# A change to a kernel

A Trainium2 kernel in Tile. Each change is traced through the code before it is run; then its result is given, and at the end why.

## The inputs

From the reference program:

~~~python
D_MODEL = 1024
BATCH = 1
SEQ = 256
DEPTH = 2
GRID_W = 64
EPS = 1e-6
NA_HEADS = 8
NA_HEAD_DIM = 64
NA_WIN_R = 8
NA_WIN_C = 16
NA_QCOLS = 16
NA_KCOLS = 2 * NA_WIN_C
GLA_HEADS = 4
GLA_DK = 64
GLA_DV = 128
GLA_GATE_RANK = 16
GLA_GATE_TAU = 16.0
GLA_CHUNK = 64
MLA_HEADS = 4
MLA_Q_RANK = 256
MLA_KV_RANK = 256
MLA_NOPE = 128
MLA_ROPE = 64
MLA_V = 128
MLA_QBLOCK = 128
ROPE_THETA = 10000.0
D_FF = 2816
N_BRANCH = 3
NA_W = NA_HEADS * NA_HEAD_DIM
GLA_QK_W = GLA_HEADS * GLA_DK
GLA_V_W = GLA_HEADS * GLA_DV
MLA_QK_HEAD = MLA_NOPE + MLA_ROPE
MLA_V_W = MLA_HEADS * MLA_V
IN_SPLITS = (NA_W, NA_W, NA_W,
             GLA_QK_W, GLA_QK_W, GLA_V_W, GLA_V_W, GLA_GATE_RANK, GLA_GATE_RANK,
             MLA_Q_RANK, MLA_KV_RANK, MLA_ROPE,
             N_BRANCH * D_MODEL)
D_IN = 6752
kernel_name = "hybrid_na_gla_mla_macaron_encoder"
~~~

The reference program's inputs, by name, type and shape:

~~~text
x: float32 [1, 256, 1024]
ffn1_norm: float32 [2, 1024]
ffn1_w1: float32 [2, 1024, 2816]
ffn1_w3: float32 [2, 1024, 2816]
ffn1_w2: float32 [2, 2816, 1024]
mix_norm: float32 [2, 1024]
w_in: float32 [2, 1024, 6752]
na_q_norm: float32 [2, 64]
na_k_norm: float32 [2, 64]
na_rpb: float32 [2, 8, 15, 31]
gla_gf_up: float32 [2, 16, 256]
gla_gf_bias: float32 [2, 256]
gla_gb_up: float32 [2, 16, 256]
gla_gb_bias: float32 [2, 256]
gla_out_norm: float32 [2, 128]
mla_cq_norm: float32 [2, 256]
mla_ckv_norm: float32 [2, 256]
mla_w_uq: float32 [2, 256, 768]
mla_w_ukv: float32 [2, 256, 1024]
mla_q_norm: float32 [2, 192]
mla_k_norm: float32 [2, 192]
w_br_na: float32 [2, 512, 1024]
w_br_gla: float32 [2, 512, 1024]
w_br_mla: float32 [2, 512, 1024]
w_out: float32 [2, 1024, 1024]
ffn2_norm: float32 [2, 1024]
ffn2_w1: float32 [2, 1024, 2816]
ffn2_w3: float32 [2, 1024, 2816]
ffn2_w2: float32 [2, 2816, 1024]
~~~

## The kernel

This version passes the check below. Parts that the changes do not touch are left out, as marked.

~~~python
import numpy as np
import concourse.bass as bass
import concourse.tile as tile
from concourse import mybir
F32 = mybir.dt.float32
F32R = mybir.dt.float32r
BF = mybir.dt.bfloat16
I32 = mybir.dt.int32
AF = mybir.ActivationFunctionType
ALU = mybir.AluOpType
AX = mybir.AxisListType
DEPTH = 2
D = 1024
SEQ = 256
DFF = 2816
NCH = DFF // 256
NB = DFF // 128
EPS = 1e-6
GATE0 = 416
GATEN = 408
SPLIT_AHEAD = 2
RAW_BUFS = 3
HL_BUFS = 4
S2_BUFS = 31
FIRST_R = 2
ROW = {}
# ... lines 27 to 30 left out
ROWN = _o
COL = {"naq": 0, "nak": 1, "gf": 2, "gb": 4}
COLN = 6
class Task:
    def __init__(self, gen, wait):
        self.gen, self.wait, self.done = gen, wait, False
def body(tc, T):
# ... lines 38 to 40 left out
    with ctx:
        ctx.enter_context(tc.manual_schedule())
        cst = ctx.enter_context(tc.tile_pool(name="cst", bufs=1))
        wp = ctx.enter_context(tc.tile_pool(name="wp", bufs=1))
        sp = ctx.enter_context(tc.tile_pool(name="sp", bufs=1))
        sm = ctx.enter_context(tc.tile_pool(name="sm", bufs=1))
        pp = ctx.enter_context(tc.tile_pool(name="pp", bufs=1, space=bass.MemoryType.PSUM))
        PE, ACT, DVE, POOL = nc.tensor, nc.scalar, nc.vector, nc.gpsimd
        def s2(shape=(128, 512), dt=F32):
            return sp.tile(list(shape), dt, name="s2", tag="s2", bufs=S2_BUFS)
        def small(n, dt=F32, tag="sm", bufs=24):
            return sm.tile([128, n], dt, name=tag, tag=tag, bufs=bufs)
        def bank(tag, bufs):
            return pp.tile([128, 512], F32, name=tag, tag=tag, bufs=bufs)
        acc_t = lambda: bank("acc", 4)
        tr_t = lambda: bank("ta", 4)
        at_t = lambda: bank("ta", 4)
        units = []
        for l in range(DEPTH):
            W = T["layers"][l]
            for c in range(NB):
                units.append((W["f1_w13"][c], 2048))
            for u in range(NCH):
                units.append((W["f1_w2"][u], 2048))
            def add(nm):
                for kh in range(2):
                    units.append((W["in_" + nm][kh], 2048))
            add("m")
            add("gr")
            add("r")
            units.append((W["uq"], 1536))
            add("nv")
            add("nq")
            units.append((W["ukv"], 2048))
            add("gv")
            add("nk")
            for j in range(2):
                units.append((W["in_qk"][j], 2048))
# ... lines 79 to 93 left out
        NU = len(units)
        raws, hls = {}, {}
        st = {"dma": 0, "hi": 0, "lo": 0, "next": 0}
        def dma_to(i):
            while st["dma"] <= min(i, NU - 1):
                j = st["dma"]
                ap, F = units[j]
                r = wp.tile([128, 2048], F32, name="raw", tag="raw", bufs=RAW_BUFS)
                if j == 0:
                    for q in range(4):
                        nc.sync.dma_start(out=r[:, q * 512:q * 512 + 512], in_=ap[:, q * 512:q * 512 + 512])
                else:
                    nc.sync.dma_start(out=r[:, :F], in_=ap)
                raws[j] = r
                st["dma"] += 1
        def half(p):
            j, h = divmod(p, 2)
            F = units[j][1]
            return j, h, slice(h * F // 2, (h + 1) * F // 2)
        def emit_hi():
            j, h, sl = half(st["hi"])
            dma_to(j)
            if h == 0:
                hls[j] = wp.tile([128, 2, 2048], F32R, name="hl", tag="hl", bufs=HL_BUFS)
            ACT.activation(out=hls[j][:, 0, sl], in_=raws[j][:, sl], func=AF.Copy)
            st["hi"] += 1
        def emit_lo():
            j, h, sl = half(st["lo"])
            hl, r = hls[j], raws[j]
            DVE.tensor_tensor(out=hl[:, 1, sl], in0=r[:, sl], in1=hl[:, 0, sl].bitcast(F32), op=ALU.subtract)
            st["lo"] += 1
            if h == 1:
                del raws[j]
                dma_to(j + RAW_BUFS)
        def split_to(n):
            n = min(n, 2 * NU)
            while st["lo"] < n:
                if st["hi"] == st["lo"]:
                    emit_hi()
                emit_lo()
        def unit():
            i = st["next"]
            st["next"] += 1
            split_to(2 * i + 3)
            return hls[i]
        def fill():
            lim = 2 * min(st["next"] + SPLIT_AHEAD, NU)
            while st["lo"] < st["hi"]:
                emit_lo()
            for _ in range(2 if st["hi"] < lim - 1 else 1):
                if st["hi"] < lim:
                    emit_hi()
        tasks = []
        def step(tk):
            try:
                tk.wait = next(tk.gen) or 1
            except StopIteration:
                tk.done = True
                tasks.remove(tk)
        def tick(fill_last=False):
            if not fill_last:
                fill()
            for tk in list(tasks):
                if tk.done:
                    continue
                tk.wait -= 1
                if tk.wait <= 0:
                    step(tk)
            if fill_last:
                fill()
        def spawn(gen, wait=1):
            tk = Task(gen, wait)
            tasks.append(tk)
            return tk
        def finish(tk):
            while not tk.done:
                step(tk)
        x = cst.tile([128, 2, D], F32, name="x")
        idt = cst.tile([128, 128], F32, name="idt")
        xT = cst.tile([128, 2, 2, 8, 128], F32R, name="xT")
        gates = cst.tile([128, 2, 2048], F32, name="gates")
        rope = cst.tile([128, 2, 2, 64], F32, name="rope")
        am = cst.tile([128, 64], I32, name="am")
        aT = [cst.tile([128, 2, 2, 128], F32, name=f"aT{t}") for t in range(2)]
        gcol = cst.tile([128, 8], F32, name="gcol")
        mhalf = cst.tile([128, 16], F32, name="mhalf")
        ones = cst.tile([128, 1], F32, name="ones")
        zT = cst.tile([32, 2, 256], F32R, name="zT")
        def load_consts():
            nc.gpsimd.dma_start(out=rope, in_=T["rope"])
            nc.gpsimd.dma_start(out=am, in_=T["am"])
            for t in range(2):
                POOL.memset(aT[t], 0.0)
        def load_gain(ap):
            g = small(8, tag="gain", bufs=2)
            nc.gpsimd.dma_start(out=g, in_=ap)
            return g
        params = {}
        def load_params(l):
            W = T["layers"][l]
            row = sp.tile([128, ROWN], F32, name="row", tag="row", bufs=1)
            nc.gpsimd.dma_start(out=row, in_=W["row"].partition_broadcast(128))
            col = sp.tile([128, COLN], F32, name="col", tag="col", bufs=2)
            nc.gpsimd.dma_start(out=col, in_=W["col"])
            gup = sp.tile([32, 512], F32, name="gup", tag="gup", bufs=1)
            nc.gpsimd.dma_start(out=gup, in_=W["gup"])
            params[l] = (row, col, gup)
        def junk(n):
            return sp.tile([128, 512], BF, name="junk", tag="junk", bufs=1)[:, :n]
        def rsqrt(ss, n, count, t=None):
            if t is None:
                DVE.tensor_scalar(ss[:, :n], ss[:, :n], 1.0 / count, EPS, op0=ALU.mult, op1=ALU.add)
            else:
                DVE.tensor_scalar(ss[:, :n], ss[:, :n], rs_sq[t, count], EPS, op0=ALU.mult, op1=ALU.add)
            r = small(n)
            POOL.tensor_tensor(out=r[:, :n], in0=ss[:, :n], in1=mhalf[:, :n], op=ALU.pow)
            if t is not None:
                DVE.tensor_scalar(r[:, :n], r[:, :n], rs_x[t], None, op0=ALU.mult)
            return r
        def split_bank(ps, hi, lo, n=512):
            ACT.activation(out=hi, in_=ps, func=AF.Copy)
            DVE.tensor_tensor(out=lo, in0=ps, in1=hi.bitcast(F32), op=ALU.subtract)
        rs_x = {}
        rs_sq, rs_b, ss_x = {}, {}, {}
        def xdst(t, h):
            return [xT[:, t, w, 4 * h:4 * h + 4, :].rearrange("p k n -> p (k n)") for w in range(2)]
        def norm_task(t, h, G):
            sl = slice(h * 512, h * 512 + 512)
# ... lines 222 to 227 left out
            for k in range(4):
                kk = 4 * h + k
                ACT.activation(out=xT[:, t, 0, kk, :], in_=ps[:, k * 128:(k + 1) * 128], func=AF.Copy,
                               scale=G[:, kk:kk + 1])
            for k in range(4):
                kk = 4 * h + k
                DVE.scalar_tensor_tensor(out=xT[:, t, 1, kk, :], in0=ps[:, k * 128:(k + 1) * 128],
                                         scalar=G[:, kk:kk + 1], in1=xT[:, t, 0, kk, :].bitcast(F32),
                                         op0=ALU.mult, op1=ALU.subtract)
            ACT.activation(out=junk(512), in_=x[:, t, sl], func=AF.Square, accum_out=ss_x[t][:, h:h + 1])
# ... lines 238 to 240 left out
        def rs_task(t):
            ss = ss_x[t]
            DVE.tensor_tensor(out=ss[:, 0:1], in0=ss[:, 0:1], in1=ss[:, 1:2], op=ALU.add)
            r = rs_x[t] = small(1)
            DVE.tensor_scalar(ss[:, 1:2], ss[:, 0:1], 1.0 / D, EPS, op0=ALU.mult, op1=ALU.add)
            POOL.tensor_tensor(out=r, in0=ss[:, 1:2], in1=mhalf[:, 0:1], op=ALU.pow)
            yield 1
            for count in (64, 256):
                q = rs_sq[t, count] = small(1)
                DVE.tensor_scalar(q, r, r, 1.0 / count, op0=ALU.mult, op1=ALU.mult)
        def rs_ready():
            for t in range(2):
                finish(rs_tk[t])
        def rs_bcast():
            rs_ready()
            ps = tr_t()
            for t in range(2):
                PE.transpose(ps[:, t * 128:t * 128 + 128], rs_x[t].to_broadcast([128, 128]), idt)
            o = rs_b["x"] = sp.tile([128, 256], F32, name="rsb", tag="rsb", bufs=1)
            ACT.activation(out=o, in_=ps[:, :256], func=AF.Copy)
        def start_first():
            POOL.memset(mhalf, -0.5)
            POOL.memset(ones, 1.0)
            ACT.activation(out=junk(1), in_=ones, func=AF.Copy)
            nc.scalar.dma_start(out=gcol, in_=T["gcol"])
            nc.gpsimd.dma_start(out=idt, in_=T["ident"])
            xr = [s2((128, 2, 256)) for _ in range(4)]
            for j in range(2):
                raws[j] = wp.tile([128, 2048], F32, name="raw", tag="raw", bufs=RAW_BUFS)
            for q in range(4):
                sl = slice(q * 512, q * 512 + 512)
                nc.sync.dma_start(out=xr[q], in_=T["xT"][:, 2 * q:2 * q + 2, :])
                nc.sync.dma_start(out=raws[0][:, sl], in_=units[0][0][:, sl])
            for p in range(2):
# ... lines 275 to 277 left out
            hl = hls[0] = wp.tile([128, 2, 2048], F32R, name="hl", tag="hl", bufs=HL_BUFS)
# ... lines 279 to 282 left out
            def part(acc, hl, ks, b):
                o = acc[b][:, :256].rearrange("p (t n) -> p t n", t=2)
                for k in ks:
                    a = k * 256 + b * 128
                    mm(o, hl[:, 0, a:a + 128], xT[:, :, 0, k, :], k == 0, False)
                    mm(o, hl[:, 0, a:a + 128], xT[:, :, 1, k, :], False, False)
                    mm(o, hl[:, 1, a:a + 128], xT[:, :, 0, k, :], False, k == 7)
            accs = [[at_t(), at_t()], [acc_t(), acc_t()]]
            raw0 = raws[0]
            for q in range(4):
                sl = slice(q * 512, q * 512 + 512)
                ks = (2 * q, 2 * q + 1)
                for k in ks:
                    ACT.activation(out=xT[:, :, 0, k, :], in_=xr[q][:, k % 2, :].rearrange("p (t n) -> p t n", t=2),
                                   func=AF.Copy, scale=gcol[:, k:k + 1])
                ACT.activation(out=hl[:, 0, sl], in_=raw0[:, sl], func=AF.Copy)
                for k in ks:
                    DVE.scalar_tensor_tensor(out=xT[:, :, 1, k, :],
                                             in0=xr[q][:, k % 2, :].rearrange("p (t n) -> p t n", t=2),
                                             scalar=gcol[:, k:k + 1], in1=xT[:, :, 0, k, :].bitcast(F32),
                                             op0=ALU.mult, op1=ALU.subtract)
                DVE.tensor_tensor(out=hl[:, 1, sl], in0=raw0[:, sl], in1=hl[:, 0, sl].bitcast(F32), op=ALU.subtract)
                for b in range(2):
                    part(accs[0], hl, ks, b)
            st["next"] = 2
            for p in range(2):
                split_to(3 + p)
                for b in range(2):
                    part(accs[1], hls[1], range(4 * p, 4 * p + 4), b)
                if p == 0:
                    split_to(4)
            split_to(6)
            for t in range(2):
                ss_x[t] = small(2)
                for h in range(2):
                    ACT.activation(out=junk(512), in_=x[:, t, h * 512:h * 512 + 512], func=AF.Square,
                                   accum_out=ss_x[t][:, h:h + 1])
            for t in range(2):
                rs_tk[t] = run(rs_task(t))
                step(rs_tk[t])
            return accs
        def X(hl, k, t):
            return xT[:, t, hl, k, :]
        def mm(out, lhsT, rhs, start, stop):
            PE.matmul(out=out, lhsT=lhsT, rhs=rhs, start=start, stop=stop, skip_group_check=True)
        def burst(acc, lh, hl, ks, t, N, start, stop, k0=0):
            n = len(ks)
            for i, k in enumerate(ks):
                a, b = (i + k0) * N, (i + k0 + 1) * N
                mm(acc, lh(0, k, t), hl[:, 0, a:b], start and i == 0, False)
                mm(acc, lh(0, k, t), hl[:, 1, a:b], False, False)
                mm(acc, lh(1, k, t), hl[:, 0, a:b], False, stop and i == n - 1)
        def run(g):
            return spawn(g)
        def drain(f, t, acc):
            g = f(t, acc)
            if g is None:
                return None
            return run(g)
        def dense8(N, evac, pre=None, between=None):
            tks = []
            if pre is not None:
                ua, ub = unit(), unit()
                for t in range(2):
                    for h in range(2):
                        finish(pre[t, h])
                    acc = acc_t()
                    burst(acc[:, :N], X, ua, range(4), t, N, True, False)
                    tick(t == 0)
                    burst(acc[:, :N], X, ub, range(4, 8), t, N, False, True)
                    tks.append(drain(evac, t, acc))
                    tick()
                return tks
            accs = [acc_t(), acc_t()]
            for kh in range(2):
                u = unit()
                for t in range(2):
                    if kh == 0 and between:
                        between(t)
                    burst(accs[t][:, :N], X, u, range(4 * kh, 4 * kh + 4), t, N, kh == 0, kh == 1)
                    if kh:
                        tks.append(drain(evac, t, accs[t]))
                    tick()
            return tks
        def wide_out(first, lhs, nu, done):
            accs = {}
            hold = []
            for u in range(nu):
                hl = unit()
                if u >= nu - 2:
                    hold.append((u, hl))
                    continue
                for t in range(2):
                    if u == 0:
                        accs[t] = (acc_t(), acc_t())
                    wide_burst(accs[t], lhs, u, hl, t, u == 0, False)
                    tick()
            for t in range(2):
                for h in range(2):
                    for u, hl in hold:
                        for kk in range(2):
                            a = kk * 1024 + h * 512
                            mm(accs[t][h], lhs(0, u, kk, t), hl[:, 0, a:a + 512], False, False)
                            mm(accs[t][h], lhs(0, u, kk, t), hl[:, 1, a:a + 512], False, False)
                            mm(accs[t][h], lhs(1, u, kk, t), hl[:, 0, a:a + 512], False, u == nu - 1 and kk == 1)
                    done(t, h, accs[t][h])
                    tick(True)
        def wide_burst(acc, lhs, u, hl, t, start, stop):
            for kk in range(2):
                s, e = start and kk == 0, stop and kk == 1
                for w in range(2):
                    for h in range(2):
                        mm(acc[h], lhs(0, u, kk, t), hl[:, w, kk * 1024 + h * 512:kk * 1024 + h * 512 + 512],
                           s and w == 0, False)
                for h in range(2):
                    mm(acc[h], lhs(1, u, kk, t), hl[:, 0, kk * 1024 + h * 512:kk * 1024 + h * 512 + 512], False, e)
        def ffn(norms, after, prefetch, first=None, out=None):
            uT = {}
            def tform(i, hl, t):
                acc = acc_t()
                burst(acc[:, :256], X, hl, range(8), t, 256, True, True)
                s = s2((128, 128))
                if not rs_tk[t].done and t not in rs_x:
                    step(rs_tk[t])
                ACT.activation(out=s, in_=acc[:, :128], func=AF.Silu, scale=rs_x[t])
                DVE.scalar_tensor_tensor(out=s, in0=acc[:, 128:256], scalar=rs_x[t], in1=s,
                                         op0=ALU.mult, op1=ALU.mult)
                return s
            def tr_task(us):
                ps = tr_t().rearrange("p (k t n) -> p k t n", k=2, t=2)
                for t in range(2):
                    for i in range(2):
                        PE.transpose(ps[:, i, t, :], us[i, t], idt)
                for i in range(2):
                    o = uT[i] = s2((128, 2, 256), F32R)
                    split_bank(ps[:, i].rearrange("p t n -> p (t n)"), o[:, 0, :], o[:, 1, :])
                return
                yield
            def fdrain(i, a, b=None):
                g = s2((128, 2, 256))
                rb = rs_b["x"]
                if b is None:
                    DVE.tensor_tensor(out=g, in0=a, in1=rb[:, None, :].to_broadcast([128, 2, 256]), op=ALU.mult)
                else:
                    DVE.tensor_tensor(out=g[:, 0, :], in0=a, in1=rb, op=ALU.mult)
                    DVE.tensor_tensor(out=g[:, 1, :], in0=b, in1=rb, op=ALU.mult)
                ACT.activation(out=g[:, 0, :], in_=g[:, 0, :], func=AF.Silu)
                yield 1
                DVE.tensor_tensor(out=g[:, 0, :], in0=g[:, 0, :], in1=g[:, 1, :], op=ALU.mult)
                o = uT[i] = s2((128, 2, 256), F32R)
                ACT.activation(out=o[:, 0, :], in_=g[:, 0, :], func=AF.Copy)
                yield 1
                DVE.tensor_tensor(out=o[:, 1, :], in0=g[:, 0, :], in1=o[:, 0, :].bitcast(F32), op=ALU.subtract)
            def fform(i):
                hl = unit()
                acc = acc_t().rearrange("p (b n) -> p b n", b=2)
                for b in range(2):
                    o = acc[:, b, :].rearrange("p (t n) -> p t n", t=2)
                    for k in range(8):
                        a = k * 256 + b * 128
                        mm(o, hl[:, 0, a:a + 128], xT[:, :, 0, k, :], k == 0, False)
                        mm(o, hl[:, 0, a:a + 128], xT[:, :, 1, k, :], False, False)
                        mm(o, hl[:, 1, a:a + 128], xT[:, :, 0, k, :], False, k == 7)
                    if b == 0:
                        tick()
                if i == (FIRST_R if first is not None else 2):
                    rs_bcast()
                    if first is not None:
                        for j in range(2):
                            drains[j] = run(fdrain(j, first[j][0][:, :256], first[j][1][:, :256]))
                        for j, a in held:
                            drains[j] = run(fdrain(j, a))
                if "x" in rs_b:
                    drains[i] = run(fdrain(i, acc))
                else:
                    held.append((i, acc))
                tick()
            us, drains, held = {}, {}, []
            if first is None:
                h2 = [unit(), unit()]
                for t in range(2):
                    finish(norms[t, 0])
                    finish(norms[t, 1])
                    for i in range(2):
                        us[i, t] = tform(i, h2[i], t)
                        tick(t == 0)
                utr = spawn(tr_task(us), 2)
            for i in range(2, NB):
                fform(i)
                if i == 4:
                    prefetch()
                    if first is not None:
                        load_consts()
                    if first is None:
                        finish(utr)
            def lhs(hl, u, kk, t):
                if 2 * u + kk in drains:
                    finish(drains.pop(2 * u + kk))
                return uT[2 * u + kk][:, hl, t * 128:t * 128 + 128]
            def done(t, h, acc):
                w = 512 if out is None else 256
                for a in range(0, 512, w):
                    sl = slice(h * 512 + a, h * 512 + a + w)
                    DVE.scalar_tensor_tensor(out=x[:, t, sl], in0=acc[:, a:a + w], scalar=0.5, in1=x[:, t, sl],
                                             op0=ALU.mult, op1=ALU.add)
                    if out is not None:
                        nc.sync.dma_start(out=out[t * 128:(t + 1) * 128, sl], in_=x[:, t, sl])
                if out is None:
                    after(t, h)
            wide_out(True, lhs, NCH, done)
        def mixer(l, norms, after, prefetch):
            W = T["layers"][l]
            row, col, gup = params.pop(l)
            R = {k: row[:, a:b] for k, (a, b) in ROW.items()}
            gqk_na = small(1)
            DVE.scalar_tensor_tensor(out=gqk_na, in0=col[:, 0:1], scalar=0.125, in1=col[:, 1:2],
                                     op0=ALU.mult, op1=ALU.mult)
            sg, cn, rl, nqk, nav, gvt, ssr = {}, {}, {}, {}, {}, {}, {}
            def pow_(ss, n):
                r = small(n)
                POOL.tensor_tensor(out=r[:, :n], in0=ss[:, :n], in1=mhalf[:, :n], op=ALU.pow)
                return r
            def mean(ss, n, count, t=None):
                DVE.tensor_scalar(ss[:, :n], ss[:, :n], 1.0 / count if t is None else rs_sq[t, count], EPS,
                                  op0=ALU.mult, op1=ALU.add)
            def ev_gr(t, acc):
                s = sg[t] = s2()
                ACT.activation(out=s, in_=acc, func=AF.Silu, scale=rs_x[t])
                POOL.tensor_tensor(out=s.rearrange("p (h v) -> p h v", h=4),
                                   in0=s.rearrange("p (h v) -> p h v", h=4),
                                   in1=R["gn"][:, None, :].to_broadcast([128, 4, 128]), op=ALU.mult)
            def ev_m(t, acc):
                ss = small(2)
                for j in range(2):
                    ACT.activation(out=junk(256), in_=acc[:, j * 256:j * 256 + 256], func=AF.Square,
                                   accum_out=ss[:, j:j + 1])
                mean(ss, 2, 256, t)
                r = pow_(ss, 2)
                yield 1
                DVE.tensor_scalar(r, r, rs_x[t], None, op0=ALU.mult)
                c = cn[t] = s2()
                for j, nm in enumerate(("cq", "ckv")):
                    sl = slice(j * 256, j * 256 + 256)
                    DVE.scalar_tensor_tensor(out=c[:, sl], in0=acc[:, sl], scalar=r[:, j:j + 1], in1=R[nm],
                                             op0=ALU.mult, op1=ALU.mult)
            cT = {}
            def c_task(deps):
                for d in deps:
                    finish(d)
                yield 1
                for j in range(2):
                    ps = tr_t().rearrange("p (k t n) -> p k t n", k=2, t=2)
                    for t in range(2):
                        for k in range(2):
                            PE.transpose(ps[:, k, t, :], cn[t][:, j * 256 + k * 128:j * 256 + k * 128 + 128], idt)
                    hi, lo = s2(dt=F32R), s2(dt=F32R)
                    split_bank(ps.rearrange("p k t n -> p (k t n)"), hi, lo)
                    cT[j] = (hi, lo)
                    yield 1
            def ev_r(t, acc):
                r = rl[t] = small(96, tag="rl", bufs=2)
                DVE.tensor_scalar(r, acc[:, :96], rs_x[t], None, op0=ALU.mult)
                ACT.activation(out=gates[:, t, :GATE0], in_=acc[:, 96:512], func=AF.Copy, scale=rs_x[t])
                ssr[t] = small(1)
                ACT.activation(out=junk(64), in_=r[:, :64], func=AF.Square, accum_out=ssr[t])
            def ev_g(g):
                def f(t, acc):
                    a = GATE0 + g * GATEN
                    ACT.activation(out=gates[:, t, a:a + GATEN], in_=acc[:, :GATEN], func=AF.Copy, scale=rs_x[t])
                return f
            def ev_nqk(nm):
                def f(t, acc):
                    sq = s2()
                    ACT.activation(out=sq, in_=acc, func=AF.Square)
                    ss = small(8)
                    DVE.tensor_reduce(out=ss, in_=sq.rearrange("p (h d) -> p h d", h=8), axis=AX.X, op=ALU.add)
                    mean(ss, 8, 64, t)
                    r = pow_(ss, 8)
                    yield 1
                    DVE.tensor_scalar(r, r, rs_x[t], None, op0=ALU.mult)
                    o = nqk[nm, t] = s2()
                    DVE.tensor_tensor(out=o.rearrange("p (h d) -> p h d", h=8),
                                      in0=acc.rearrange("p (h d) -> p h d", h=8),
                                      in1=r[:, :, None].to_broadcast([128, 8, 64]), op=ALU.mult)
                return f
            def ev_copy(dst):
                def f(t, acc):
                    dst[t] = s2()
                    ACT.activation(out=dst[t], in_=acc, func=AF.Copy, scale=rs_x[t])
                return f
            def ev_v(t, acc):
                v = s2()
                ACT.activation(out=v, in_=acc, func=AF.Copy, scale=rs_x[t])
                yield 3
                for j in range(4):
                    if t == 0:
                        nav[j] = s2()
                    k0 = min(max(16 * j - 8, 0), 32)
                    for r in range(2):
                        nc.sync.dma_start(out=nav[j][64 * t + 32 * r:64 * t + 32 * r + 32, :],
                                            in_=v[64 * r + k0:64 * r + k0 + 32, :])
            yT = {}
            def normalise(P, sums):
                rs = small(2)
                DVE.reciprocal(rs, sums)
                for t in range(2):
                    (POOL if t else DVE).tensor_scalar(P[:, t, :], P[:, t, :], rs[:, t:t + 1], None, op0=ALU.mult)
            def p_trans(P):
                ps = tr_t().rearrange("p (b t n) -> p b t n", b=2, t=2)
                for t in range(2):
                    for b in range(2):
                        PE.transpose(ps[:, b, t, :], P[:, t, b * 128:b * 128 + 128], idt)
                hi, lo = s2((128, 2, 256), F32R), s2((128, 2, 256), F32R)
                split_bank(ps.rearrange("p b t n -> p b (t n)"), hi, lo)
                return hi, lo
            def ysplit(ps, key, j):
                hi, lo = s2(dt=F32R), s2(dt=F32R)
                split_bank(ps, hi, lo)
                yT[key, j] = (hi, lo)
            def four(src, base):
                ps = tr_t().rearrange("p (k t n) -> p k t n", k=2, t=2)
                for t in range(2):
                    for k in range(2):
                        a = base + k * 128
                        PE.transpose(ps[:, k, t, :], src[t][:, a:a + 128], idt)
                return ps.rearrange("p k t n -> p k (t n)")
            naT = {}
            def na_tr(nm, deps):
# ... lines 611 to 613 left out
                for j in range(2):
                    ps = four([nqk[nm, 0], nqk[nm, 1]], j * 256)
                    o = naT[nm, j] = s2((128, 2, 256))
                    if nm == "q":
                        ACT.activation(out=o.rearrange("p k (c r) -> p k r c", r=4),
                                       in_=ps.rearrange("p k (r c) -> p k r c", r=4), func=AF.Copy, scale=gqk_na)
                    else:
                        DVE.tensor_copy(o, ps)
                    yield 1
            def na_chain(deps):
# ... lines 624 to 626 left out
                def bias_load(p):
                    if p < 4:
                        bias[p] = s2((128, 2, 2, 128))
                        nc.sync.dma_start(out=bias[p], in_=W["bias"][p])
# ... lines 631 to 633 left out
                for i in range(4 + 2):
                    if i < 4:
                        bias_load(i + 1)
                        q, k = naT["q", i // 2], naT["k", i // 2]
                        ps = [at_t()[:, :256].rearrange("p (g n) -> p g n", g=2) for _ in range(2)]
                        for g in range(2):
                            for s in range(2):
# ... lines 641 to 648 left out
                        P = s2((128, 2, 2, 128))
                        Ps[i], sums[i] = P, sm_
                        b = bias.pop(i)
                        for s in range(2):
                            for g in range(2):
                                DVE.tensor_tensor_reduce(out=P[:, s, g, :], in0=ps[s][:, g, :], in1=b[:, s, g, :],
                                                         scale=1.0, scalar=-3.0e38, op0=ALU.add, op1=ALU.max,
                                                         accum_out=m[:, 2 * s + g:2 * s + g + 1])
                        DVE.tensor_scalar(m, m, -1.0, None, op0=ALU.mult)
# ... lines 658 to 663 left out
                    if i >= 2:
                        p = i - 2
                        ps = at_t()
                        PT = PTs.pop(p)
                        for j in range(4):
# ... lines 669 to 678 left out
                    if i < 4:
                        rs = small(4)
                        DVE.reciprocal(rs, sums[i])
                        P4 = Ps[i].rearrange("p s g n -> p (s g) n")
                        POOL.tensor_tensor(out=P4, in0=P4, in1=rs[:, :, None].to_broadcast([128, 4, 128]), op=ALU.mult)
                    if 1 <= i < 5:
                        P = Ps.pop(i - 1)
# ... lines 686 to 689 left out
                        PT = PTs[i - 1] = s2((128, 2, 2, 128))
                        if i % 2:
                            ACT.activation(out=PT, in_=ps, func=AF.Copy)
                        else:
                            DVE.tensor_copy(PT, ps)
                    yield 1
# ... lines 696 to 713 left out
            def ev_ukv(t, accs):
                ss = small(4)
                for h in range(4):
                    a = accs[h // 2]
                    ACT.activation(out=junk(128), in_=a[:, (h % 2) * 256:(h % 2) * 256 + 128], func=AF.Square,
                                   accum_out=ss[:, h:h + 1])
                DVE.tensor_scalar(ss, ss, ssr[t], None, op0=ALU.add)
                mean(ss, 4, 192)
                r = pow_(ss, 4)
                mv[t] = s2(dt=F32R), s2(dt=F32R)
                for j in range(2):
                    v = accs[j].rearrange("p (h n) -> p h n", h=2)[:, :, 128:]
                    vh, vl = (a.rearrange("p (h n) -> p h n", h=4)[:, 2 * j:2 * j + 2, :] for a in mv[t])
                    ACT.activation(out=vh, in_=v, func=AF.Copy)
                    DVE.tensor_tensor(out=vl, in0=v, in1=vh.bitcast(F32), op=ALU.subtract)
                yield 1
# ... lines 730 to 736 left out
            def up_proj(j, N, ev, tks):
                hl = unit()
                def go(t):
                    accs = [at_t(), at_t()]
                    for c in range(2):
                        acc = accs[c]
# ... lines 743 to 753 left out
            def mla_chain(deps):
# ... lines 755 to 757 left out
                for t in range(2):
# ... lines 759 to 761 left out
                    sn = rope[:, t, 1, :]
                    POOL.tensor_tensor(out=tm[:, :, :32], in0=r8[:, :, 32:],
                                       in1=sn[:, None, :32].to_broadcast([128, 8, 32]), op=ALU.mult)
                    POOL.tensor_tensor(out=tm[:, :, 32:], in0=r8[:, :, :32],
                                       in1=sn[:, None, 32:].to_broadcast([128, 8, 32]), op=ALU.mult)
                yield 1
                for j in range(2):
# ... lines 769 to 772 left out
                    if j == 0:
                        for t in range(2):
                            r8, cosb = mr[t], rope[:, t, 0, None, :].to_broadcast([128, 8, 64])
                            DVE.tensor_tensor(out=r8, in0=r8, in1=cosb, op=ALU.mult)
                            DVE.tensor_tensor(out=r8, in0=r8, in1=tms[t], op=ALU.add)
                    yield 1
                mrf = [mr[t].rearrange("p h d -> p (h d)") for t in range(2)]
                for nm in ("q", "k"):
                    ps = four(mrf, 0 if nm == "q" else 256)
                    hi, lo = mT[nm, "r"] = s2((128, 2, 256), F32R), s2((128, 2, 256), F32R)
                    split_bank(ps, hi, lo)
# ... lines 784 to 786 left out
                for i in range(2 + 2):
                    if i < 2:
                        ps = [at_t().rearrange("p (t n) -> p t n", t=2) for _ in range(2)]
                        for t in range(2):
                            tt = slice(t * 128, t * 128 + 128)
# ... lines 792 to 808 left out
                        for s in range(2):
                            h = 2 * i + s
                            P = Ps[h] = s2((128, 2, 256))
# ... lines 812 to 816 left out
                    if i >= 2:
                        p = i - 2
                        ps = at_t().rearrange("p (k n) -> p k n", k=2)
                        for s in range(2):
                            h = 2 * p + s
                            PT = PTs.pop(h)
# ... lines 823 to 838 left out
            def gla_gates():
# ... lines 840 to 846 left out
                for d in range(2):
                    ps = at_t().rearrange("p (k n) -> p k n", k=2)
                    for k in range(2):
                        a = d * 256 + k * 128
# ... lines 851 to 854 left out
                    for k in range(2):
                        DVE.tensor_scalar(y[:, k, :], ps[:, k, :], col[:, 2 + 2 * d + k:3 + 2 * d + k], None, op0=ALU.add)
                    yield 1
                for d in range(2):
# ... lines 859 to 865 left out
                keep = s2()
                POOL.memset(keep, 1.0)
                POOL.memset(keep.rearrange("p (c n) -> p c n", n=64)[:, :, 0], 0.0)
                for d in range(2):
                    y, lt = Y[d], L[d]
# ... lines 871 to 873 left out
                    if d == 0:
                        DVE.tensor_tensor_scan(lf, keep, yf, 0.0, op0=ALU.mult, op1=ALU.add)
                    else:
                        rev = lambda a: bass.AP(tensor=a.tensor, offset=a.offset + 511, ap=[a.ap[0], [-1, 512]])
                        DVE.tensor_tensor_scan(rev(lf), keep, rev(yf), 0.0, op0=ALU.mult, op1=ALU.add)
                    l8 = lt.rearrange("p k (c n) -> p (k c) n", c=4)
                    y8 = y.rearrange("p k (c n) -> p (k c) n", c=4)
                    last = (63, 0)[d]
                    DVE.tensor_tensor(out=y8, in0=l8[:, :, last:last + 1].to_broadcast([128, 8, 64]), in1=l8,
                                      op=ALU.subtract)
                    yield 1
# ... lines 885 to 894 left out
            def gla_chain(deps):
                for d in deps:
                    finish(d)
                for d in range(2):
                    DVE.scalar_tensor_tensor(out=E[d], in0=gqk["q"], scalar=0.125, in1=E[d], op0=ALU.mult, op1=ALU.mult)
                    DVE.tensor_tensor(out=L[d], in0=L[d], in1=gqk["k"], op=ALU.mult)
                    POOL.tensor_tensor(out=Y[d], in0=Y[d], in1=gqk["k"], op=ALU.mult)
                    yield 1
                for t in range(2):
                    tt = slice(t * 128, t * 128 + 128)
                    pa = [at_t()[:, :256].rearrange("p (d k n) -> p d k n", d=2, k=2) for _ in range(2)]
                    for d in range(2):
                        for k in range(2):
# ... lines 908 to 912 left out
                    for s in range(2):
                        for cc in range(2):
                            p = slice(cc * 64, cc * 64 + 64)
                            o = aT[t][p, s, :, p]
                            ACT.activation(out=o, in_=pa[s][p, 0], func=AF.Copy)
                            DVE.copy_predicated(o, am[p, None, :].to_broadcast([64, 2, 64]), pa[s][p, 1])
                    yield 1
                kT = {}
                for t in range(2):
# ... lines 922 to 925 left out
                    kT[t] = s2((128, 2, 2, 128))
                    ACT.activation(out=kT[t], in_=ps, func=AF.Copy)
                yield 1
                S = {}
                where = {(0, 0): (0, 0), (0, 2): (0, 1), (1, 2): (0, 2), (0, 1): (1, 0), (1, 3): (1, 1), (1, 1): (1, 2)}
                for k in range(2):
                    pe = [at_t().rearrange("p (c n) -> p c n", c=4) for _ in range(2)]
                    for i in range(3):
                        for s in range(2):
# ... lines 935 to 941 left out
                    for d in range(2):
                        cs = (0, 1, 2) if d == 0 else (3, 2, 1)
                        Sn = S[d, k] = s2((128, 3, 128))
                        for i, c in enumerate(cs):
                            par, slot = where[d, c]
                            if i == 0:
                                DVE.tensor_copy(Sn[:, 0, :], pe[par][:, slot, :])
                            else:
                                DVE.scalar_tensor_tensor(out=Sn[:, i, :], in0=Sn[:, i - 1, :],
                                                         scalar=dec[d][:, k * 4 + c:k * 4 + c + 1],
                                                         in1=pe[par][:, slot, :], op0=ALU.mult, op1=ALU.add)
                    yield 1
                yield 1
                ys = {}
                for t in range(2):
                    po = [at_t().rearrange("p (k n) -> p k n", k=4) for _ in range(2)]
                    for k in range(2):
                        for s in range(2):
                            h = 2 * k + s
                            mm(po[s][:, k, :], aT[t][:, s, k, :], gvt[t][:, h * 128:h * 128 + 128], True, False)
                        for s in range(2):
                            r = slice(s * 64, s * 64 + 64)
                            for c, d in ((0, 1), (1, 0), (1, 1)) if t == 0 else ((2, 0), (3, 0), (2, 1)):
                                cc = c % 2
                                mm(po[s][cc * 64:cc * 64 + 64, k, :], E[d][r, k, c * 64:c * 64 + 64],
# ... lines 967 to 1003 left out
            for j, nm in enumerate(("q", "k")):
                hl = unit()
                acc = acc_t().rearrange("p (b n) -> p b n", b=2)
                for b in range(2):
                    o = acc[:, b, :].rearrange("p (t n) -> p t n", t=2)
                    for k in range(8):
                        a = k * 256 + b * 128
                        mm(o, hl[:, 0, a:a + 128], xT[:, :, 0, k, :], k == 0, False)
                        mm(o, hl[:, 0, a:a + 128], xT[:, :, 1, k, :], False, False)
                        mm(o, hl[:, 1, a:a + 128], xT[:, :, 0, k, :], False, k == 7)
                    if b == 0:
                        tick()
                gqk[nm] = s2((128, 2, 256))
                DVE.tensor_tensor(out=gqk[nm], in0=acc, in1=rs_b["x"][:, None, :].to_broadcast([128, 2, 256]),
                                  op=ALU.mult)
                tick()
# ... lines 1020 to 1024 left out
            def sig_task():
                for q in range(4):
                    for t in range(2):
                        sl = slice(q * 512, q * 512 + 512)
                        ACT.activation(out=gates[:, t, sl], in_=gates[:, t, sl], func=AF.Sigmoid)
                        yield 1
            sig_tk = spawn(sig_task())
            late = {}
            def ev_late(h):
                def f(t, acc):
                    late[h, t] = s2()
                    ACT.activation(out=late[h, t], in_=acc, func=AF.Sigmoid, scale=rs_x[t])
                return f
# ... lines 1038 to 1040 left out
            def branch(i, key):
                lh = lambda hl, k, t: yT[key, k // 2][hl][:, (k % 2) * 256 + t * 128:(k % 2) * 256 + t * 128 + 128]
                for h in range(2):
                    hl = unit()
                    for t in range(2):
                        acc = acc_t()
                        burst(acc, lh, hl, range(4), t, 512, True, True)
                        if i < 2:
                            g = gates[:, t, i * 1024 + h * 512:i * 1024 + h * 512 + 512]
                        else:
                            g = late.pop((h, t))
                        if i == 0:
                            m = mixed[h, t] = s2()
                            DVE.tensor_tensor(out=m, in0=acc, in1=g, op=ALU.mult)
                        else:
                            m = mixed[h, t]
                            DVE.tensor_tensor(out=g, in0=acc, in1=g, op=ALU.mult)
                            e = DVE if i == 2 else POOL
                            e.tensor_tensor(out=m, in0=m, in1=g, op=ALU.add)
                        if i == 2:
                            mt[h, t] = spawn(mix_task(h, t), 2)
                        tick()
            def mix_task(h, t):
                m = mixed.pop((h, t))
                ps = tr_t()
                for k in range(4):
                    PE.transpose(ps[:, k * 128:k * 128 + 128], m[:, k * 128:k * 128 + 128], idt)
                split_bank(ps, *xdst(t, h))
                return
                yield
# ... lines 1071 to 1076 left out
            def lhs(hl, u, kk, t):
                finish(mt[u // 2, t])
                return X(hl, 2 * u + kk, t)
            def done(t, h, acc):
                sl = slice(h * 512, h * 512 + 512)
                DVE.tensor_tensor(out=x[:, t, sl], in0=acc, in1=x[:, t, sl], op=ALU.add)
                after(t, h)
            wide_out(True, lhs, 4, done)
        def spawner(ap, into, params_of=None):
            G = []
            def f(t, h):
                into[t, h] = spawn(norm_task(t, h, G[0]), 1)
            def prefetch():
                G.append(load_gain(ap))
                if params_of is not None:
                    load_params(params_of)
            return f, prefetch
        first = start_first()
        n = None
        for l in range(DEPTH):
            W = T["layers"][l]
            nm, n2 = {}, {}
            ffn(n, *spawner(W["gm"], nm, l), first=first if l == 0 else None)
            mixer(l, nm, *spawner(W["g2"], n2))
            if l + 1 < DEPTH:
                n = {}
                ffn(n2, *spawner(T["layers"][l + 1]["g1"], n))
            else:
                ffn(n2, None, lambda: None, out=T["out"])
def _tok(a):
    return np.ascontiguousarray(a)
def _k4(w):
    n = w.shape[1]
    return _tok(w.reshape(2, 4, 128, n).transpose(0, 2, 1, 3).reshape(2, 128, 4 * n))
def _kt(w, kk):
    k, n = w.shape
    return _tok(w.reshape(k // (128 * kk), kk, 128, n).transpose(0, 2, 1, 3).reshape(k // (128 * kk), 128, kk * n))
def _rel_index():
    j, q, p = np.arange(4)[:, None, None], np.arange(64)[:, None], np.arange(128)
    r, c = q % 4, 16 * j + q // 4
    k0 = np.clip(16 * j - 8, 0, 32)
    kr, kc = p // 32, k0 + p % 32
    c0 = np.clip(c - 8, 0, 48)
    ok = (kc >= c0) & (kc < c0 + 16)
    dr = np.broadcast_to(kr - r + 7, ok.shape)
    dc = np.clip(kc - c + 15, 0, 30)
    return dr, dc, ok
def _rope():
    half = 32
    import jax
    import jax.numpy as jnp
    with jax.default_device(jax.devices("cpu")[0]):
        inv = 10000.0 ** (-jnp.arange(half, dtype=jnp.float32) / half)
        ang = jnp.arange(SEQ, dtype=jnp.float32)[:, None] * inv[None, :]
        cos, sin = np.asarray(jnp.cos(ang)), np.asarray(jnp.sin(ang))
    a = np.stack([np.concatenate([cos, cos], 1), np.concatenate([-sin, sin], 1)], 1)
    return _tok(a.reshape(2, 128, 2, 64).transpose(1, 0, 2, 3)).astype(np.float32)
def layout(inp):
    A = {}
    A["x"] = _tok(inp["x"].reshape(SEQ, D))
    A["xT"] = _tok(inp["x"].reshape(SEQ, 8, 128).transpose(2, 1, 0))
    A["gcol"] = _tok(inp["ffn1_norm"][0].reshape(8, 128).T)
    A["ident"] = np.eye(128, dtype=np.float32)
# ... lines 1140 to 1143 left out
    for l in range(DEPTH):
# ... lines 1145 to 1178 left out
        col[:, 0] = np.tile(inp["na_q_norm"][l], 2)
        col[:, 1] = np.tile(inp["na_k_norm"][l], 2)
# ... lines 1181 to 1190 left out
_OUTS = [((1, SEQ, D), "float32")]
def kernel(**inputs):
# ... lines 1193 to 1196 left out
    T = {"layers": [{} for _ in range(DEPTH)]}
    for name, a in arrays.items():
        ap = nc.dram_tensor("in_" + name, a.shape, mybir.dt.from_np(a.dtype), kind="ExternalInput").ap()
        if name[0] == "l" and name[2] == "_":
            T["layers"][int(name[1])][name[3:]] = ap
        else:
            T[name] = ap
    T["out"] = nc.dram_tensor("out_x", (SEQ, D), F32, kind="ExternalOutput").ap()
# ... lines 1205 to 1209 left out
~~~

## The check

Each version is built for the chip and then run in the instruction-level simulator with its race detector on. The run must end, and the outputs must be finite and agree with the reference within bounds. A version can fail by a data race, a semaphore race, a deadlock, NaN or inf, wrong values, a read of memory that it has not written, or a refusal by the build. The simulator fills memory that was never written with NaN and refuses most reads of bytes that still belong to an earlier tile. Tile gives a tile its slot at its first write; tiles of one tag take their slots in the order in which the code first writes them, while other ready work may be reordered; a deadlock over slots is found when the kernel is built. The race detector takes semaphore waits and drains, with what follows from them, as order. Queue order serves between TensorE's matmuls and transposes, except in the row-tile case below; on another engine it does not order a compute instruction's write after an earlier compute instruction's read, whatever the distance. It also counts as data races, when nothing orders them, two engines on one PSUM bank and 32-partition quadrant, reads included; two matmuls from different row tiles of one tiling mode into one bank and quadrant; and two Pool instructions in which different Q7 cores both read or both write the same 16 partitions, the cores being counted from each operand's start partition. A wait on an engine's compute instruction covers its earlier compute instructions. Most reads of SBUF or PSUM bytes last written under another tensor's name are refused, padding included.

## Change 1, to the kernel above

~~~diff
--- before.py
+++ after.py
@@ -422,7 +422,11 @@
                 g = s2((128, 2, 256))
                 rb = rs_b["x"]
                 if b is None:
-                    DVE.tensor_tensor(out=g, in0=a, in1=rb[:, None, :].to_broadcast([128, 2, 256]), op=ALU.mult)
+                    for j in range(2):
+                        ACT.activation(out=g[:, j, :], in_=a[j][:, 256:], func=AF.Copy)
+                        DVE.tensor_tensor(out=g[:, j, :], in0=a[j][:, :256], in1=g[:, j, :], op=ALU.add)
+                    POOL.tensor_tensor(out=g, in0=g, in1=rb[:, None, :].to_broadcast([128, 2, 256]), op=ALU.mult)
+                    yield 1
                 else:
                     DVE.tensor_tensor(out=g[:, 0, :], in0=a, in1=rb, op=ALU.mult)
                     DVE.tensor_tensor(out=g[:, 1, :], in0=b, in1=rb, op=ALU.mult)
@@ -435,14 +439,14 @@
                 DVE.tensor_tensor(out=o[:, 1, :], in0=g[:, 0, :], in1=o[:, 0, :].bitcast(F32), op=ALU.subtract)
             def fform(i):
                 hl = unit()
-                acc = acc_t().rearrange("p (b n) -> p b n", b=2)
+                acc = [(at_t() if first is not None and i == 3 else acc_t()) for _ in range(2)]
                 for b in range(2):
-                    o = acc[:, b, :].rearrange("p (t n) -> p t n", t=2)
+                    o = acc[b].rearrange("p (w t n) -> p w t n", w=2, t=2)
                     for k in range(8):
                         a = k * 256 + b * 128
-                        mm(o, hl[:, 0, a:a + 128], xT[:, :, 0, k, :], k == 0, False)
-                        mm(o, hl[:, 0, a:a + 128], xT[:, :, 1, k, :], False, False)
-                        mm(o, hl[:, 1, a:a + 128], xT[:, :, 0, k, :], False, k == 7)
+                        both = xT[:, :, :, k, :].rearrange("p t w n -> p w t n")
+                        mm(o, hl[:, 0, a:a + 128], both, k == 0, False)
+                        mm(o[:, 0], hl[:, 1, a:a + 128], xT[:, :, 0, k, :], False, k == 7)
                     if b == 0:
                         tick()
                 if i == (FIRST_R if first is not None else 2):
~~~

### Trace

1. The diff, hunk by hunk.
   - `fdrain`, branch `b is None`: one DVE multiply out of PSUM becomes, for each `j`, an ACT copy of `a[j][:, 256:]` into `g[:, j, :]` and a DVE add of `a[j][:, :256]`. A POOL multiply of `g` by `rb` and an extra `yield 1` follow. Touched: two PSUM banks, one `s2` tile, `rsb`.
   - `fform`, allocation: `acc` changes from one bank to a list of two. The tag is `acc`, except `ta` at `i == 3` of the first ffn.
   - `fform`, matmuls: three of 256 columns become one of 512 (`both`) and one of 256 into `o[:, 0]`.

2. Shapes. `xT` is [128, t2, w2, k8, n128], so `xT[:, :, :, k, :]` is [128, t, w, n], and the rearrange gives [128, 2, 2, 128] with steps 1024, 2048 and 1. `o` is `acc[b]` viewed as (w t n), contiguous, also [128, 2, 2, 128]. That is 512 fp32, 2 KiB, exactly one bank, within the 512-column limit of the Trainium skill's page "PSUM — Partial Sum Buffer". The moving operand has three free dims with partitions in dim 0; F32R moving operands of 512 columns already occur in `wide_burst`. `o[:, 0]` and `xT[:, :, 0, k, :]` are both [128, 2, 128]. The shapes agree.

3. Do the written bits give the right sums? At k = 0, `mm(o, ..., both, k == 0, False)` clears the bank's bits and writes all 512 columns. The next matmul, start False, adds to columns 0 to 255. At k = 4 both add. At k = 7 the second carries stop, while columns 256 to 511 never receive a stop. The skill's PSUM page says `last_mm` has no observable effect, and `mm` passes `skip_group_check=True`. Each `b` has its own bank, so its start clears nothing of the other's. The result is hi·xhi + lo·xhi in w = 0 and hi·xlo in w = 1.

4. Does `fdrain` rebuild the old sum? `g[:, j] = a[j][:, 256:]`, then `a[j][:, :256]` is added: the same three products. Multiplying by `rb` over [128, 2, 256] matches the (t n) column order of `rsb`. Silu then acts on `g[:, 0, :]` as before. Only rounding order differs. The `first` drains pass `b`, so they take the unchanged `else` branch. `held` stays empty: in either kind of ffn, `rs_bcast()` at i = 2 runs before the test on `rs_b`.

5. Operand legality. The ACT copy goes PSUM to SBUF. The DVE add has one PSUM input and `g` from SBUF, so the limit of one PSUM tensor input on VectorE holds. POOL sees only `g` and `rb`, both SBUF, with a middle broadcast like the one in `ev_gr`. All operands start at partition 0, so each Q7 core stays on its own 16 partitions.

6. Could ACT and DVE meet in one bank? For j = 0, ACT reads `a[0]` and DVE reads `a[0]` too, but the DVE add takes `g[:, 0, :]`, which that ACT copy writes; Tile's semaphore for this dependency orders them. For j = 1, ACT reads `a[1]`, another bank, while DVE may still be on `a[0]`. PE is then filling other live tiles, which never share a bank. POOL waits for both adds, and the Silu waits for POOL through `g`. No unordered pair remains.

7. Can slots deadlock in the first ffn? `start_first` holds two `ta` banks (`accs[0]`) and two `acc` banks (`accs[1]`). `fform(2)` takes the other two `acc` banks. `rs_bcast` takes a third `ta` bank. Drains 0, 1 and 2 are spawned with wait 1, and the closing `tick()` steps each once, emitting every PSUM read of those banks before the first yield. `fform(3)` then takes the fourth `ta` bank and one freed by drain 0 or by the `rsb` copy. `fform(4)` takes two `acc` banks whose readers in drain 1 are emitted. The left-out lines of `start_first` fall before this and are not judged.

8. A middle trip: `fform(10)` needs the two banks of `fform(8)`, whose reads were emitted in the tick ending `fform(8)`. At the last trip, `fform(21)` reuses the banks of 19, and `wide_out` then takes four `acc` banks whose readers, drains 20 and 21, have had their first step. In the later ffns `tform` emits its own reads at once, so four `acc` banks suffice there too. The new `yield 1` falls after the PSUM reads, so it holds no bank.

9. Does the longer life of `g` exhaust the 31 `s2` slots? Each `fform` has two ticks. `g` of i is written at the end of i and last read in the fourth step, in the middle of i + 2. `uT[i]` is first written in the third step, at the end of i + 1. In that tick the older drain runs first, then the new `g`: at most 22 `uT` tiles plus two or three `g`. The four `us` tiles of `tform` are released by `utr`, at the latest by `finish(utr)` at i = 4, when few `uT` exist. The peak is about 25 of 31.

10. Is `uT` ready before its reader? `lhs` runs `finish(drains.pop(2 * u + kk))`, which steps the generator to its end however many yields it has. For drain 21, still unfinished after `fform(21)`, the remaining steps are emitted by later ticks or by that `finish`. The writes precede the matmuls in code order.

11. Is `rsb`, bufs 1, overwritten while a drain still needs it? The POOL multiply sits before the first `yield`, so every read of an `rsb` tile is emitted within its own ffn. The next `rs_bcast` waits for those reads.

12. `xT` in w = 1 is now read by the first matmul of each k. `norm_task`, in its printed lines, and `start_first` write both w, and `finish(norms[t, 0])` and `finish(norms[t, 1])` precede `fform` in later ffns. These bytes have a writer under that name.

13. Weighing. No fault was found. The riskiest new accesses are the paired ACT and DVE reads of one bank, closed by the add's `in1=g[:, j, :]`, and the doubled bank demand, closed by the `tick()` that ends each `fform`. Small doubt remains over the builder's view of the three-dim moving pattern. The forecast is a pass.

Verdict before the run: it passes the check (chance of passing: 89 in 100).

### Result

The version passed the check.

## Why change 1 passed

A near version deadlocked:

~~~text
DeadlockException: Deadlock detected!
Tile ta_317 (needed by I-318, InstMatmult from kernel.py::258) is waiting for a slot of tag 'ta' (without tag= or offset=, a tile's tag is its name) of pool 'pp' (bufs=4); all of that tag's slots are held by ta_111, ta_112, ta_272, ta_273.
Tile raw_360 (needed by I-361, InstDMACopy from kernel.py::106) is waiting for a slot of tag 'raw' (without tag= or offset=, a tile's tag is its name) of pool 'wp' (bufs=3); all of that tag's slots are held by raw_218, raw_249, raw_323.
If the tiles on a line above must be live at the same time, raise bufs= for their tag or give some of them another tag.
  line 1209, in kernel: with tile.TileContext(nc) as tc:
~~~

From that version to this one:

~~~diff
--- before.py
+++ after.py
@@ -440,5 +440,5 @@
             def fform(i):
                 hl = unit()
-                acc = [acc_t() if i % 2 else at_t() for _ in range(2)]
+                acc = [(at_t() if first is not None and i == 3 else acc_t()) for _ in range(2)]
                 for b in range(2):
                     o = acc[b].rearrange("p (w t n) -> p w t n", w=2, t=2)
~~~

The tightest place is the `ta` tag at `fform(2)` of the first ffn. `accs = [[at_t(), at_t()], [acc_t(), acc_t()]]` keeps two `ta` banks live, and their reader, the first `fdrain` task, needs `rb = rs_b["x"]`. That value comes from `rs_bcast`, which itself needs a `ta` bank through `ps = tr_t()`.

The line `acc = [(at_t() if first is not None and i == 3 else acc_t()) for _ in range(2)]` puts `fform(2)` on the two free `acc` banks. `rs_bcast` then has the third `ta` bank. By `fform(3)` the first reads of drains 0, 1 and 2 have been emitted, so its two `ta` banks can come free.

The near version's `acc_t() if i % 2 else at_t()` gave `fform(2)` two `ta` banks. The message shows four holders, `ta_111`, `ta_112`, `ta_272`, `ta_273`: by the printed code `accs[0]` and `fform(2)`, its only `ta` tiles before `rs_bcast`. `ta_317` is needed at line 258, which counts to the transpose in `rs_bcast`. The reads of `accs[0]` take `rb`, the value that transpose leads to. The reads of `fform(2)`, an ACT copy and a DVE add per bank, do not take `rb`, but the code emits them after `rs_bcast`, into an `s2` tile first written after that of drain 0, whose first write needs `rb`. The stalled `raw_360` load is likely downstream. The rule, four slots per tag, comes from the code's `bank("ta", 4)` and the message.

On a chip. No chip run of this version is shown, and a pass in the simulator leaves that open.

The trace in hindsight. The forecast was right. Step 7 decided it: it counts two `ta` banks for `accs[0]`, `acc` banks for `fform(2)` and a third `ta` bank for `rs_bcast`.

Step 13 credits the bank demand to "the `tick()` that ends each `fform`"; at `fform(2)` `rs_bcast` runs before that tick, and the choice of tag is what leaves it a slot.

Step 11 is false: "every read of an `rsb` tile is emitted within its own ffn". `mixer` also reads `rs_b["x"]`, in the `gqk` multiply, emitted at once.

Step 9 says "about 25 of 31"; in emission order the printed ffn code peaks at 23, 21 `uT` and two `g`.

The pass settles the doubt about the three-dim moving pattern for the builder. Left-out lines of `start_first` and `norm_task` were not judged.

To carry over. When a change doubles a tile's PSUM banks or moves them to another tag, count that tag's slots at the point where a helper needs one more slot to produce the value that the holders' readers wait for.
